# A change to a kernel

A Trainium2 kernel in raw Bass. Each change is traced through the code before it is run; then its result is given, and at the end why.

## The inputs

From the reference program:

~~~python
D_MODEL = 1024
BATCH = 1
SEQ = 512
DEPTH = 2
A_HEADS = 16
A_KV_HEADS = 4
A_HEAD_DIM = 64
A_REP = A_HEADS // A_KV_HEADS
IDX_HEADS = 8
IDX_DIM = 64
IDX_TOPK_MAX = 256
Q_BLOCK = 128
A_Q = A_HEADS * A_HEAD_DIM
A_KV = A_KV_HEADS * A_HEAD_DIM
A_IN = A_Q + 2 * A_KV + IDX_HEADS * IDX_DIM + IDX_DIM + IDX_HEADS
A_SPLITS = (A_Q, A_Q + A_KV, A_Q + 2 * A_KV, A_Q + 2 * A_KV + IDX_HEADS * IDX_DIM,
            A_Q + 2 * A_KV + IDX_HEADS * IDX_DIM + IDX_DIM)
B_HEADS = 4
B_DK = D_MODEL // 2 // B_HEADS
B_DV = D_MODEL // B_HEADS
B_GATE_RANK = 16
B_GATE_TAU = 16.0
B_CHUNK = 64
B_QK = B_HEADS * B_DK
B_V = B_HEADS * B_DV
B_IN = 2 * B_QK + 2 * B_V + B_GATE_RANK
B_SPLITS = (B_QK, 2 * B_QK, 2 * B_QK + B_V, 2 * B_QK + 2 * B_V)
D_FF = 4 * D_MODEL
ROPE_THETA = 500000.0
ROT_DIM = A_HEAD_DIM // 4
LN_EPS = 1e-5
RMS_EPS = 1e-6
DN_ALPHA = (2 * DEPTH) ** 0.25
DN_BETA = (8 * DEPTH) ** -0.25
N_A_LAYERS = (DEPTH + 1) // 2
N_B_LAYERS = DEPTH // 2
DEPTH_2 = 1
def setup_inputs(seed=0):
    out = dict(first_inputs(seed))
    for name, value in second_inputs(seed + 1).items():
        if name != "x":
            out[name + "_2"] = value
    return out
def setup_inputs(seed=0):
    import zlib
    import numpy as np
    out = dict(_drawn_inputs(seed))
    spreads = {}
    factors = {'b_b_a': 5.668,
     'b_g_norm': 8.0,
     'norm_mix_g_2': 8.0,
     'q_norm_g_2': 8.0,
     'k_norm_g_2': 8.0,
     'conv_b_2': 200.0,
     'mlstm_norm_g_2': 31.79,
     'norm_ffn_g_2': 11.503,
     'final_norm_g_2': 22.954}
    for name, (base, spread) in spreads.items():
        noise = np.random.default_rng([zlib.crc32(name.encode()), seed]).standard_normal(out[name].shape)
        drawn = base * np.exp(spread * noise) if base else spread * noise
        out[name] = jnp.asarray(drawn.astype(out[name].dtype))
    for name, factor in factors.items():
        out[name] = (out[name] * factor).astype(out[name].dtype)
    return out
~~~

## The kernel

This version passes the check below. Parts that the changes do not touch are left out, as marked.

~~~python
from contextlib import ExitStack
import numpy as np
import concourse.bass as bass
from concourse import mybir
F = mybir.dt.float32
R = mybir.dt.float32r
I32 = mybir.dt.int32
U8 = mybir.dt.uint8
ALU = mybir.AluOpType
ACT = mybir.ActivationFunctionType
AX = mybir.AxisListType.X
P = 128
T = 4
# ... lines 14 to 82 left out
        self.order, self.user, self.before = list(range(8)), [None] * 8, {}
# ... lines 84 to 88 left out
        self.before[name], self.user[b], self.of[name] = self.user[b], name, b
# ... lines 90 to 180 left out
                    elif q == (1 if n == 0 else 0):
                        plan_ada(16 + n)
            if n > 0:
                for c in range(2):
                    plan(mlp_w_down[i], (n - 1) * 512, 4, c * 512, 512)
    wa, wb, w2 = a_w_in[0], b_w_in[0], w_in_2[0]
    slots(0, 1)
    plan_tok(wa, 1536, 512)
    plan(wa, 0, 8, 2048, 72)
    plan_tok(wa, 1024, 512)
    plan_tok(wa, 0, 512)
    plan_tok(wa, 512, 512)
    slots(1, 0, 2, 3)
    mixed.append(len(chunks))
    plan_pair(a_w_o[0])
    plan_mlp(0)
    slots(1, 0)
    plan(wb, 0, 8, 0, 256)
    plan(wb, 0, 8, 256, 256)
    slot_of[len(chunks)] = 4
    chunks.append(([(wb[:, 3072:3088].rearrange("(k p) n -> p k n", p=P), 0, 16)], 8, 16))
    plan(wb, 0, 8, 512, 256)
    plan(wb, 0, 8, 768, 256)
    for n in range(4):
        plan_tok(wb, 1024 + 512 * n, 512)
    slots(1, 0, 2, 3)
    mixed.append(len(chunks))
    plan_pair(b_w_o[0])
    plan_mlp(1)
    slots(1, 0, 2)
    plan_tok(w2, 0, 512)
    for r0 in (0, 512):
        plan(w2, r0, 4, 512, 256)
        parts, nk, n = chunks[-1]
        gates = w2[r0:r0 + 512, 2816:2832].rearrange("(k p) n -> p k n", p=P)
        chunks[-1] = (parts + [(gates, n, 16)], nk, n + 16)
    slots(0, 1)
    for n in range(2):
        plan(w2, 0, 8, 768 + n * 256, 256)
    plan_tok(w2, 2304, 512)
    for n in range(2, 4):
        plan(w2, 0, 8, 768 + n * 256, 256)
    plan_tok(w2, 1792, 512)
    slots(0, 1, 2, 3)
    mixed.append(len(chunks))
    plan_pair(w_out_2[0])
    slots(1, 0)
    for n in range(len(FG) + 1):
        if n < len(FG):
            f0, nf = FG[n]
            for q in range(nf // 2):
                plan(w_gate_2[0], 0, 8, (f0 + 2 * q) * P, 256)
                plan(w_up_2[0], 0, 8, (f0 + 2 * q) * P, 256)
        if n > 0:
            f0, nf = FG[n - 1]
            for c in range(2):
                plan(w_down_2[0], f0 * P, nf, c * 512, 512)
    return chunks, slot_of, ada_of, mixed
def program(nc, x, positions, a_w_in, a_w_o, b_w_in, b_w_a2, b_b_a, b_g_norm, b_w_o, ln_mix_g, ln_mix_b,
            mlp_w_up, mlp_w_down, ln_mlp_g, ln_mlp_b, c_2, w_ada_2, b_ada_2, norm_mix_g_2, w_in_2, q_norm_g_2,
            k_norm_g_2, conv_w_2, conv_b_2, gate_b_2, mlstm_norm_g_2, w_out_2, norm_ffn_g_2, w_gate_2, w_up_2,
            w_down_2, final_norm_g_2, cst, lmask, cols, posn, out):
    ctx = ExitStack()
    with ctx:
        def sb(name, shape, dt=F):
            return ctx.enter_context(nc.sbuf_tensor(name, shape, dt))
        def sem(name):
            return ctx.enter_context(nc.semaphore(name))
        h = sb("h", [P, T, D])
        with nc.sbuf_tensor("xf", [P, 8192], F) as xf:
            pass
        xh = sb("xh", [P, 8, SEQ], R)
        xl = sb("xl", [P, 8, SEQ], R)
        raw = sb("raw", [P, NRAW, CH])
        wh = sb("wh", [P, NHL, CH], R)
        wl = sb("wl", [P, NHL, CH], R)
        with nc.sbuf_tensor("rz", [P, T, 1024], F) as rz:
            pass
        uh = sb("uh", [P, 2, 4, SEQ], R)
        with nc.sbuf_tensor("pl", [P, 8, SEQ], F) as pl:
# ... lines 261 to 266 stand in the diff
        stats = sb("stats", [P, T, 2, 6])
        mv = sb("mv", [P, T, 2])
        rsv = sb("rsv", [P, 64])
        rsy = sb("rsy", [P, 64])
        rsa = sb("rsa", [P, 64])
        rsh = sb("rsh", [P, 64])
        posi = sb("posi", [P, T], I32)
        rot = sb("rot", [P, 2, T, 16])
        iw = sb("iw", [P, T, 8])
        m8 = sb("m8", [P, 8])
        att = sb("att", [P, 3, 16, T])
        ssq = sb("ssq", [P, T, 4])
        ebl = sb("ebl", [P, 4, 4])
        s32 = sb("s32", [P, 16])
        root = sb("root", [P, 16])
        epsilon = sb("epsilon", [P, 2])
        q_rms = sb("q_rms", [P, 32])
        gg = sb("gg", [P, T, 16])
        g2_ = sb("g2_", [P, T, 16])
        acol = sb("acol", [P, 2, T, 4])
        ecol = sb("ecol", [P, 2, T, 4])
        den = sb("den", [P, 2, 2, 2])
        with nc.sbuf_tensor("A", [P, 13344], F) as A:
            pass
        wal = sb("wal", [P, 2, 128], R)
        sb("lead", [P, 1792])
        wh2 = sb("wh2", [P, CH], R)
        sb("gap", [P, 2048])
        wl2, wh3, wl3 = sb("wl2", [P, CH], R), sb("wh3", [P, CH], R), sb("wl3", [P, CH], R)
        bank = [ctx.enter_context(nc.psum_tensor(f"bank{i}", [P, 512], F)) for i in range(8)]
        sums = nc.dram_tensor("sums", (12, 2, T, P), F, kind="Internal").ap()
        rows_m = nc.dram_tensor("rows_m", (2, 4, SEQ), F, kind="Internal").ap()
        s_gemm = Signal(sem("s_gemm"))
        s_turn = Signal(sem("s_turn"))
        s_mm = Signal(sem("s_mm"))
        s_high = Signal(sem("s_high"))
        s_xhigh = Signal(sem("s_xhigh"))
        s_act = Signal(sem("s_act"))
        s_low = Signal(sem("s_low"))
        s_xlow = Signal(sem("s_xlow"))
        s_xhalf = Signal(sem("s_xhalf"))
        s_row = Signal(sem("s_row"))
        s_step = Signal(sem("s_step"))
        s_plow = Signal(sem("s_plow"))
        s_pool = Signal(sem("s_pool"))
        s_raw = [sem(f"s_raw{i}") for i in range(NRAW)]
        s_h = [sem(f"s_h{t}") for t in range(T)]
        s_in = sem("s_in")
        s_ident = sem("s_ident")
        s_first = sem("s_first")
        s_gb = sem("s_gb")
        s_sums = sem("s_sums")
        s_inv = [sem(f"s_inv{i}") for i in range(3)]
        s_inv_b = [sem(f"s_inv_b{i}") for i in range(2)]
        s_rows = sem("s_rows")
        s_maxima = [sem(f"s_maxima{i}") for i in range(4)]
        s_out = sem("s_out")
        signals = [s_gemm, s_turn, s_mm, s_high, s_xhigh, s_act, s_low, s_xlow, s_xhalf, s_row, s_step, s_plow, s_pool]
        G_WA2, G_M2, G_QK, G_FIN = 5, 9, 11, 12
        banks = Banks()
        chunks, slot_of, ada_of, mixed = weight_plan(a_w_in, a_w_o, b_w_in, b_w_o, mlp_w_up, mlp_w_down, w_ada_2, w_in_2, w_out_2,
                                            w_gate_2, w_up_2, w_down_2)
        slots = [(wh[:, 0], wl[:, 0]), (wh[:, 1], wl[:, 1]), (wh2, wl2), (wh3, wl3), (wal[:, 0], wal[:, 1])]
        last_in, slot_before = {}, {}
        for i, slot in slot_of.items():
            slot_before[i] = last_in.get(slot)
            last_in[slot] = i
        lent = {i: key for i0, key in zip(mixed, ("o1", "o2", "o3")) for i in (i0 + 2, i0 + 3)}
        pool_low = (5, 6, 7, 8, 9)
        def low_of(i):
            return (s_plow if i in pool_low else s_low).at(i)
        def landed(i):
            return s_raw[i % NRAW], 16 * sum(len(chunks[k][0]) for k in range(i % NRAW, i + 1, NRAW))
        def col(n, width):
            return small[:, n:n + width]
        ident = C[:, C_ID:C_ID + P]
        ones = C[:, C_ONE:C_ONE + P]
        CB = C[:, C_CB:C_CB + P]
        CBT = C[:, C_CBT:C_CBT + P]
        BADA, GNC, MNC = col(576, 48), col(624, 8), col(640, 4)
        BA, CC, GM, GF, CVB = col(0, 4), col(8, 8), col(16, 8), col(24, 8), col(72, 8)
        CW = col(32, 40).rearrange("p (w k) -> p w k", k=8)
        GB = col(80, 16)
        SH1, SC1, SH2, SC2 = col(96, 8), col(104, 8), col(112, 8), col(120, 8)
        GC1, GC2 = col(240, 8), col(248, 8)
        mod_cols = [SH1, SC1, GC1, SH2, SC2, GC2]
        LNC = {(n, i): col(256 + 16 * j + 8 * i, 8) for j, n in enumerate(("mg", "mb", "fg", "fb")) for i in range(2)}
        CS1, CS2 = col(128, 8), col(136, 8)
        ln_rs = small[:, 144:148]
        mrs = small[:, 632:636]
        cond = small[:, 232:240]
        rs = small[:, 216:232]
        sqj = small[:, 320:576]
        gqn, gkn = col(320, 64), col(384, 64)
        small_loads = [(posi[:, :], posn), (A[:, 12288:13312], lmask), (col(0, 80), cols[:, 0:80]), (col(256, 64), cols[:, 80:144]),
                       (GNC, cols[:, 192:200]), (MNC, cols[:, 200:204]), (BADA, cols[:, 144:192]),
                       (GB, gate_b_2[0].partition_broadcast(P))]
        small_loads.insert(0, (C[:, P:C_END], cst[:, P:C_END]))
        S0 = (s_in, 16 * len(small_loads))
        acc = A[:, 4096:6144]
        mid = [A[:, 12288:12800], A[:, 12800:13312]]
        ada_rows = A[:, 12288:12800]
        quarter = [A[:, 12288 + 256 * i:12544 + 256 * i] for i in range(4)]
        def span(p):
            return slice(256 * p, 256 * p + 256) if p < 2 else slice(P * p, P * p + P)
        AFF = [(t, q) for t in range(T) for q in range(2)]
        rb = A[:, 0:2048].rearrange("p (n s) -> p n s", n=4)
        pf = small[:, 148:152]
        ang = small[:, 152:184]
        nn = small[:, 184:216]
        a3 = ang.rearrange("p (t k) -> p t k", t=T)
        n3 = nn.rearrange("p (t k) -> p t k", t=T)
        cosd, sind = rot[:, 0, :, :], rot[:, 1, :, :]
        qT = A[:, 0:4096].rearrange("p (j s) -> p j s", j=8)
        iqT = A[:, 0:2048].rearrange("p (j s) -> p j s", j=4)
        ikT = A[:, 2048:2560].rearrange("p (j s) -> p j s", j=1)
        kT = A[:, 4096:6144].rearrange("p (j s) -> p j s", j=4)
        vt = A[:, 6144:7168].rearrange("p (t n) -> p t n", t=T)
        bias = A[:, 7168:9216].rearrange("p (t n) -> p t n", t=T)
        tmp = A[:, 9216:11264].rearrange("p (t n) -> p t n", t=T)
        kd = A[:, 11264:13312].rearrange("p (t n) -> p t n", t=T)
        kd1 = gb[:, 1536:2048].rearrange("p (t n) -> p t n", t=T)
        ikf = A[0:72, 11264:11776]
        picked = gb[:, 1024:1536]
        rel = [A[:, 11264 + 512 * i:11776 + 512 * i] for i in range(4)]
        PB1 = [rz[:, i // 2, 512 * (i % 2):512 * (i % 2) + 512] for i in range(8)]
        LAG = 2
        B_UNITS, B_OUT, B_MEM, ANY = (0, 1, 2, 3, 5), (4,), (6, 7), range(8)
        DIVIDED = {"A": 7, "B": 4}
# ... lines 396 to 402 stand in the diff
        gq = A[:, 0:2048].rearrange("p (h s) -> p h s", h=4)
        gk_ = A[:, 2048:4096].rearrange("p (h s) -> p h s", h=4)
        gv = A[:, 4096:8192].rearrange("p (t n) -> p t n", t=T)
        bb = A[:, 8192:10240].rearrange("p (h s) -> p h s", h=4)
        wb = [A[:, 10240 + 512 * i:10752 + 512 * i].rearrange("p (h s) -> p h s", h=4) for i in range(4)]
        ATs = [v.rearrange("p (h s) -> p h s", h=4) for v in (A[:, 12288:12800], A[:, 12800:13312], gb[:, 0:512], gb[:, 512:1024])]
        ST = gb[:, 1024:2048].rearrange("p (h n) -> p h n", h=4)
        zz = A[:, 4096:6144].rearrange("p (h s) -> p h s", h=4)
        z2 = A[:, 6144:8192].rearrange("p (h s) -> p h s", h=4)
        alow = A[0:16, 12288:12800]
        UNITS = [(c, n) for c in range(4) for n in range(8)]
        def xn(t):
            return A[:, 4096 + (t % 2) * 1024:5120 + (t % 2) * 1024]
        ym = A[:, 0:2048].rearrange("p (t n) -> p t n", t=T)
        qT2 = A[:, 2048:4096].rearrange("p (j s) -> p j s", j=4)
# ... lines 418 to 429 stand in the diff
        Db = [rzf[:, 3072:3584], rzf[:, 3584:4096], C[:, C_RC:C_RC + 512]]
        PTs = [xf[:, 2048 * i:2048 * i + 2048].rearrange("p (b s) -> p b s", b=T) for i in range(2)]
        STm = [xf[:, 4096 + 2048 * i:6144 + 2048 * i].rearrange("p (b s) -> p b s", b=T) for i in range(2)]
        PB2 = [pl[:, 4 + i] for i in range(4)]
        Mb = [raw[:, 0, 512 * i:512 * i + 512] for i in range(4)]
        SCL = 128.0 ** -0.5
        MEM = [(hh, d) for hh in range(4) for d in range(2)]
        CELLS = [(m, t) for m in range(len(MEM)) for t in range(T)]
        def keys(m, t):
            return (t * P, SEQ) if MEM[m][1] == 0 else (0, (t + 1) * P)
        def others(m, t):
            return ((t + 1) * P, SEQ) if MEM[m][1] == 0 else (0, t * P)
        OFF = [cell for cell in CELLS if others(*cell)[1] > others(*cell)[0]]
        def maxima(m):
            return s_maxima[m % 4], 16 * (m // 4 + 1)
        def maxima_read(m):
            return s_act.at(("Db", m, T - 2 if MEM[m][1] == 0 else T - 1))
        G1, G2 = A[:, 4096:5120], A[:, 5120:6144]
        fg = gb[:, 0:1024]
        mo = [gb[:, 1024:1536], gb[:, 1536:2048]]
        def xo(t):
            return A[:, (t % 2) * 1024:(t % 2) * 1024 + 1024]
        facc = A[:, 8192:12288].rearrange("p (t n) -> p t n", t=T)
        ub = A[:, 0:4096].rearrange("p (i s) -> p i s", i=8)
        dst_name = {"m2": "xn", "o3": "xo"}
        CORNERS = [(0, 0), (1, 0), (0, 1), (1, 1), (2, 0), (2, 1), (3, 0), (3, 1)]
        def tensor_program(pe):
            w = Waits(pe)
            cur = Cursor(chunks, ada_of)
            jobs, summed = [], []
            def skip(i):
                pass
            def parts(i):
                nk, ncol = chunks[i][1:3]
                H, L = (v[:, 0:nk * ncol].rearrange("p (k n) -> p k n", k=nk) for v in slots[slot_of[i]])
                return H, L, nk, ncol
            def turn(key, src, nt, ready):
                for j in range(nt):
                    b = banks.take((key, j))
                    w.wait_ge(*banks.free((key, j), s_act.sem))
                    w.wait_ge(*ready)
                    for t in range(T):
                        step = pe.transpose(bank[b][:, t * P:(t + 1) * P], src[:, t, j * P:(j + 1) * P], ident)
                    step.then_inc(*s_turn.up((key, j)))
            def gemm_tok(key, n, x_key, ticks=0, last_ticks=None, after=None, before=None, x_ready=None, among=ANY):
                for t in range(T):
                    banks.take((key, t), True, among)
                k0 = 0
                while k0 < 8:
                    if k0 and last_ticks is not None:
                        drain(jobs)
                        ticks = last_ticks
                    i = cur.take(skip)
                    H, L, nk, ncol = parts(i)
                    assert ncol == n, (ncol, n)
                    for t in range(T):
                        if before and k0 == 0:
                            before(t)
                        w.wait_ge(*(low_of(i) if i else s_low.at("first")))
                        o = bank[banks.of[key, t]][:, 0:n]
                        if k0 == 0:
                            w.wait_ge(*banks.free((key, t), s_act.sem))
                        for k in range(nk):
                            kk = k0 + k
                            if k == nk // 2:
                                w.wait_ge(*low_of(i))
                            w.wait_ge(*s_xlow.at(x_ready(t, kk) if x_ready else (x_key, kk)))
                            X, Y = xh[:, kk, t * P:(t + 1) * P], xl[:, kk, t * P:(t + 1) * P]
                            pe.matmul(o, X, H[:, k, :], start=kk == 0, stop=False)
                            pe.matmul(o, X, L[:, k, :], start=False, stop=False)
                            step = pe.matmul(o, Y, H[:, k, :], start=False, stop=kk == 7)
                        names = [(key, t)] if k0 + nk == 8 else []
                        if t == T - 1:
                            names.append(("chunk", i))
                        step.then_inc(*s_gemm.up(*names))
                        if k0 + nk == 8:
                            banks.drop((key, t))
                            if after:
                                after(t)
                        tick(jobs, ticks)
# ... lines 510 to 797 left out
            for t in range(1, T):
                n = P * (t + 1)
                for hh in range(8):
                    half = slice(64 * (hh % 2), 64 * (hh % 2) + 64)
                    b = banks.take(("index", t, hh))
                    w.wait_ge(*banks.free(("index", t, hh), s_act.sem))
                    w.wait_ge(*s_act.at(("iqT", 3)))
                    w.wait_ge(*s_act.at(("ikT2", 0)))
                    pe.matmul(bank[b][:, 0:n], iqT[half, hh // 2, t * P:(t + 1) * P], ikT[half, 0, 0:n],
                              start=True, stop=True).then_inc(*s_mm.up(("index", t, hh)))
# ... lines 808 to 930 left out
                turn_row("x4", t, xn(t), s_act.at(("xn", t)))
            i = [cur.take(skip), cur.take(skip)]
            for t in range(T):
                if t > 1:
                    turn_alone("x4", t, xn(t), s_act.at(("xn", t)))
                b = banks.take(("q2", t))
                w.wait_ge(*banks.free(("q2", t), s_act.sem))
                for k in range(8):
                    H, L = parts(i[k // 4])[0:2]
                    w.wait_ge(*low_of(i[k // 4]))
                    w.wait_ge(*s_xlow.at(("x4", 0 if t < 2 else t, k)))
                    X, Y = xh[:, k, t * P:(t + 1) * P], xl[:, k, t * P:(t + 1) * P]
                    pe.matmul(bank[b][:, :], X, H[:, k % 4, :], start=k == 0, stop=False)
                    pe.matmul(bank[b][:, :], X, L[:, k % 4, :], start=False, stop=False)
                    step = pe.matmul(bank[b][:, :], Y, H[:, k % 4, :], start=False, stop=k == 7)
                step.then_inc(*s_gemm.up(("q2", t), *([("chunk", n) for n in i] if t == T - 1 else [])))
            def gates(d):
                for name, src, c0 in (("gi", gg, 8 * d), ("gf", g2_, 8 * d + 4)):
                    b = banks.take((name, d))
                    w.wait_ge(*banks.free((name, d), s_act.sem))
                    w.wait_ge(*s_step.at("lf"))
                    for t in range(T):
                        step = pe.transpose(bank[b][0:4, t * P:(t + 1) * P], src[:, t, c0:c0 + 4], ident)
                    step.then_inc(*s_turn.up((name, d)))
            def gate_columns(d):
                p = slice(32 * d, 32 * d + 4)
                ir, fr = A[p, 0:512], A[p, 512:1024]
                b = banks.take(("gc", d))
                w.wait_ge(*banks.free(("gc", d), s_act.sem))
                w.wait_ge(*s_step.at(("gn", d)))
                for t in range(T):
                    pe.transpose(bank[b][:, t * 4:t * 4 + 4], ir[:, t * P:(t + 1) * P], ident[p, p])
                    step = pe.transpose(bank[b][:, 16 + t * 4:20 + t * 4], fr[:, t * P:(t + 1) * P], ident[p, p])
                step.then_inc(*s_turn.up(("gc", d)))
            def b_ready(hd):
                return [s_act.at(("qT2", 3)), s_act.at(("kT2", 1)), s_act.at(("k2", T - 1))]
            heads = attend("B", PB2, PTs, qT2, kT2, lambda kb, g: v2[:, kb, g * 64:g * 64 + 64], 8, 4, False, b_ready)
            def small_jobs():
                for step in range(32):
                    if step == 10:
                        turn("qT2", tm, 4, s_step.at("rope q"))
                    if step in (17, 18):
                        gates(step - 17)
                    if step == 20:
                        turn("kT2", kd2, 2, s_step.at("rope k"))
                    if step in (28, 30):
                        gate_columns((step - 28) // 2)
                    if step in (28, 30):
                        next(heads)
                    yield
            jobs.append(small_jobs())
            gemm_tok("k2", 272, "x4", 1)
            for n in range(2):
                gemm_T(("conv", n), "x4", 1)
            gemm_tok("og", 512, "x4", 1)
            for n in range(2, 4):
                gemm_T(("conv", n), "x4", 1)
            gemm_tok("v2", 512, "x4", 1, among=range(4, 8))
            drain(jobs)
            busy = ["heads"]
            def until_done(heads):
                yield from heads
                busy.clear()
            def memory():
                def score(m, t):
                    hh = MEM[m][0]
                    c0, c1_ = keys(m, t)
                    b = banks.take(("S", m, t), False, B_MEM if busy else ANY)
                    w.wait_ge(*banks.free(("S", m, t), s_act.sem))
                    w.wait_ge(*s_act.at(("conv", 7)))
                    pe.matmul(bank[b][:, 0:c1_ - c0], mqk[:, 4 + hh, t * P:(t + 1) * P], mqk[:, hh, c0:c1_],
                              start=True, stop=True).then_inc(*s_mm.up(("S", m, t)))
                def outcome(m, tt):
                    hh, d = MEM[m]
                    b = banks.take(("hm", m, tt), False, B_MEM if busy else ANY)
                    w.wait_ge(*banks.free(("hm", m, tt), s_act.sem))
                    w.wait_ge(*s_step.at(("ST", m, T - 1)))
                    w.wait_ge(*s_act.at(("v2", T - 1)))
                    w.wait_ge(*s_step.at("vx1"))
                    for t in (2 * tt, 2 * tt + 1):
# ... lines 1011 to 1017 stand in the diff
                    for t in range(T):
                        yield
                        if m < len(MEM):
                            score(m, t)
                        if m and t % 2 == 0:
                            outcome(m - 1, t // 2)
            side_by_side(until_done(heads), memory(), jobs)
            UH, UL = (v[:, :, :, :].rearrange("p a f s -> p (a f) s") for v in (uh, ul))
            def u_ready(k):
                return s_xlow.at(("B", "o", k) if k < 4 else ("ymT", k - 4))
            def first_column(c, i):
                for t in range(T):
                    banks.take(("o3", t, c), True)
                H, L, nk, ncol = parts(i)
                w.wait_ge(*low_of(i))
                for k in range(nk):
                    w.wait_ge(*u_ready(k))
                    for t in range(T):
                        o = bank[banks.of["o3", t, c]][:, :]
                        if k == 0:
                            w.wait_ge(*banks.free(("o3", t, c), s_act.sem))
                        X, Y = UH[:, k, t * P:(t + 1) * P], UL[:, k, t * P:(t + 1) * P]
                        pe.matmul(o, X, H[:, k, :], start=k == 0, stop=False)
                        pe.matmul(o, X, L[:, k, :], start=False, stop=False)
                        step = pe.matmul(o, Y, H[:, k, :], start=False, stop=False)
                step.then_inc(*s_gemm.up(("chunk", i)))
            first_column(0, cur.take(skip))
            for n, gc in enumerate((GC1, GC2)):
                for c in range(2):
                    b = banks.take(("G", n, c))
                    w.wait_ge(*banks.free(("G", n, c), s_act.sem))
                    w.wait_ge(*s_step.at(("mod", 2)))
                    for j in range(4):
                        kk = 4 * c + j
                        step = pe.matmul(bank[b][:, j * P:(j + 1) * P], gc[:, kk:kk + 1].broadcast_to([P, P]), ident,
                                         start=True, stop=True)
                    step.then_inc(*s_mm.up(("G", n, c)))
            for j in range(4):
                b = banks.take(("ymT", j))
                w.wait_ge(*banks.free(("ymT", j), s_act.sem))
                for t in range(T):
                    w.wait_ge(*s_step.at(("ym", t)))
                    step = pe.transpose(bank[b][:, t * P:(t + 1) * P], ym[:, t, j * P:(j + 1) * P], ident)
                step.then_inc(*s_turn.up(("ymT", j)))
            first_column(1, cur.take(skip, 2))
            cross("o3", UH, UL, 4, u_ready, 4, False, "x5", [("gate", 0, 0), ("upg", 0, 0)], xo, lambda t: s_act.at(("xo", t)))
            for n in range(len(FG) + 1):
                if n < len(FG):
                    for q in range(1 if n == 0 else 0, FG[n][1] // 2):
                        gemm_T(("gate", n, q), "x5")
                        gemm_T(("upg", n, q), "x5")
                if n > 0:
                    down("m3", n - 1, FG[n - 1][1], n == len(FG))
            assert cur.used == len(chunks), (cur.used, len(chunks))
        def scalar_program(act):
            w = Waits(act)
            cur = Cursor(chunks, ada_of)
            jobs = []
            def high(i):
                if i in ada_of:
                    return
                n = chunks[i][1] * chunks[i][2]
                if i == 0:
                    w.wait_ge(s_first, 16)
                    act.activation(wh[:, 0, 0:n // 2], raw[:, 0, 0:n // 2], ACT.Copy).then_inc(*s_high.up("first"))
                    w.wait_ge(*landed(i))
                    act.activation(wh[:, 0, n // 2:n], raw[:, 0, n // 2:n], ACT.Copy).then_inc(*s_high.up(i))
                    return
                w.wait_ge(*landed(i))
                if slot_before[i] is not None:
                    w.wait_ge(*s_gemm.at(("chunk", slot_before[i])))
                if lent.get(i) == "o1":
                    w.wait_ge(*s_mm.at(("A", "o", 7, 1)))
                    if slot_of[i] == 3:
                        w.wait_ge(*s_xlow.at(("A", "o", 7)))
                elif lent.get(i) == "o2":
                    w.wait_ge(*s_turn.at(("y", "row", T - 1)))
                elif lent.get(i) == "o3":
                    w.wait_ge(*s_mm.at(("hm", len(MEM) - 1, 1)))
                act.activation(slots[slot_of[i]][0][:, 0:n], raw[:, i % NRAW, 0:n], ACT.Copy).then_inc(*s_high.up(i))
# ... lines 1098 to 1290 left out
            for t in range(1, T):
                n = P * (t + 1)
                for hh in range(8):
                    w.wait_ge(*s_mm.at(("index", t, hh)))
                    if n_rel > 3:
                        w.wait_ge(*s_step.at(("index", n_rel - 4)))
                    act.activation(rel[n_rel % 4][:, 0:n], bank[banks.of["index", t, hh]][:, 0:n], ACT.Relu,
                                   scale=0.125).then_inc(*s_act.up(("index", t, hh)))
                    banks.read["index", t, hh] = s_act.at(("index", t, hh))
# ... lines 1300 to 1449 left out
            def gates(d):
# ... lines 1451 to 1456 left out
                copy_to(("gf", d), Mr[d], bank[banks.of.get(("gf", d), 0)][0:4, :])
# ... lines 1458 to 1471 left out
            def small_jobs():
                for step in range(32):
# ... lines 1474 to 1476 left out
                    if step == 8:
                        w.wait_ge(*s_act.at(("k2", T - 1)))
                        act.activation(sq_k, kd2[:, :, :], ACT.Square).then_inc(*s_act.up("sq k"))
# ... lines 1480 to 1500 left out
            def evict_k2(t, ps):
                kk = kd2[:, t, :].rearrange("p (g q k) -> p g q k", g=2, q=2)
# ... lines 1503 to 1523 left out
            def evict_v2(t, ps):
                w.wait_ge(*s_step.at("rope k"))
                copy_to(("v2", t), vx[:, t, :, 0:128], ps.rearrange("p (h n) -> p h n", h=4))
# ... lines 1527 to 1534 left out
            def memory():
                def decay(m, t):
                    n = OFF.index((m, t))
                    hh, d = MEM[m]
# ... lines 1539 to 1543 left out
                    act.activation(Db[n % 3][:, 0:o1 - o0], Mb[m % 4][:, o0:o1], ACT.Exp, bias=acol[:, d, t, hh:hh + 1],
# ... lines 1545 to 1554 left out
                def squares(m, tt):
                    hh = MEM[m][0]
                    for t in (2 * tt, 2 * tt + 1):
                        w.wait_ge(*s_step.at(("hm", m, t)))
                        w.wait_ge(*s_act.now())
                        act.activation(sqj[:, 128:256], ym[:, t, hh * P:(hh + 1) * P], ACT.Square,
                                       accum_out=ssq[:, t, hh:hh + 1]).then_inc(*s_act.up(("hsq", t, hh)))
# ... lines 1562 to 1639 left out
        def vector_program(dve):
# ... lines 1641 to 1980 left out
            for t in range(1, T):
                n = P * (t + 1)
                s_ = bias[:, t, 0:n]
                for hh in range(8):
                    r, w_ = rel[n_rel % 4], iw[:, t, hh:hh + 1]
                    w.wait_ge(*s_act.at(("index", t, hh)))
                    if hh == 0:
# ... lines 1988 to 2249 left out
            def gates(d):
# ... lines 2251 to 2257 left out
                dve.tensor_tensor_scan(rv(fr), onerow, rv(Mr[d]), 0.0, ALU.mult, ALU.add).then_inc(*s_step.up())
# ... lines 2259 to 2262 left out
                dve.tensor_tensor_scan(rv(Mr[d]), rv(ir), rv(ir), 0.0, ALU.max, ALU.max).then_inc(*s_step.up(("Mr", d)))
                w.wait_ge(*s_step.now())
                dve.tensor_tensor(fr, fr, Mr[d], ALU.add).then_inc(*s_step.up(("gn", d)))
# ... lines 2266 to 2271 left out
            rope_k = norm_rope("k", kd2.rearrange("p t (g k) -> p t g k", k=64), sq_k.rearrange("p t (g k) -> p t g k", k=64),
                               4, gkn, tab, s32[:, 0:16])
            def small_jobs():
                for step in range(32):
# ... lines 2276 to 2294 left out
                    if step == 19:
                        dve.memset(vx[:, :, :, 128:130], 1.0).then_inc(*s_step.up("vx1"))
# ... lines 2297 to 2319 left out
            def memory():
                def weigh(m, t):
# ... lines 2322 to 2324 left out
                    S, q = STm[m % 2], slice(t * P, (t + 1) * P)
# ... lines 2326 to 2338 left out
                def divide(m, tt):
                    hh, d = MEM[m]
# ... lines 2341 to 2343 left out
                    dve.tensor_tensor(dn, dn, ecol[:, d, 2 * tt:2 * tt + 2, hh], ALU.max).then_inc(*s_step.up())
# ... lines 2345 to 2348 left out
                    for t in (2 * tt, 2 * tt + 1):
                        o = (t % 2) * 256
                        yv = ym[:, t, hh * P:(hh + 1) * P]
# ... lines 2352 to 2372 left out
            for t in range(T):
                z = gb[:, t * 512:(t + 1) * 512]
                w.wait_ge(*s_act.at(("oz", t)))
                for hh in range(4):
                    yv = ym[:, t, hh * P:(hh + 1) * P]
                    dve.scalar_tensor_tensor(yv, yv, rs[:, 4 * t + hh:4 * t + hh + 1], z[:, hh * P:(hh + 1) * P], ALU.mult,
# ... lines 2379 to 2485 left out
        def gpsimd_program(pool):
# ... lines 2487 to 2523 left out
                pool.tensor_tensor(pl[:, j], pl[:, j], inv[j % 3], ALU.mult).then_inc(*s_pool.up(("A", "div", j)))
# ... lines 2525 to 2552 left out
            def heads():
                for u in range(8 * T // 2 + LAG + DIVIDED["B"] + 2):
                    g = u - LAG - DIVIDED["B"]
                    if g >= 0 and g % T == T - 1 and g < 8 * T // 2:
# ... lines 2557 to 2559 left out
                        pool.tensor_tensor(pl[:, j], pl[:, j], inv_b[j % 2], ALU.mult).then_inc(*s_pool.up(("B", "div", j)))
                    yield
            def memory():
                def masked(m):
                    hh, d = MEM[m]
# ... lines 2565 to 2567 left out
                    pool.tensor_tensor(Dd[m % 2], acol[:, d, :, hh].unsqueeze(2).broadcast_to([P, T, P]),
# ... lines 2569 to 2583 left out
        def sync_program(sp):
# ... lines 2585 to 2595 left out
            def spread(key, j):
                q = j if key == "A" else 8 + j
                bufs, arrived = (inv, s_inv) if key == "A" else (inv_b, s_inv_b)
# ... lines 2599 to 2609 left out
            def spread_maxima(m):
                hh, d = MEM[m]
# ... lines 2612 to 2614 left out
                sp.dma_start(Mb[m % 4], rows_m[d, hh].partition_broadcast(P)).then_inc(s_maxima[m % 4], 16)
# ... lines 2616 to 2624 left out
            for i in range(NRAW, len(chunks)):
# ... lines 2626 to 2630 left out
                if i == mixed[2] + 1:
                    for d in range(2):
                        w.wait_ge(*s_step.at(("Mr", d)))
                        sp.dma_start(rows_m[d], Mr[d]).then_inc(s_rows, 16)
# ... lines 2635 to 2697 left out
~~~

## The check

Each version is built for the chip and then run in the instruction-level simulator with its race detector on. The run must end, and the outputs must be finite and agree with the reference within bounds. A version can fail by a data race, a semaphore race, a deadlock, NaN or inf, wrong values, a read of memory that it has not written, or a refusal by the build. The simulator fills memory that was never written with NaN and refuses most reads of bytes that still belong to an earlier tile.

## Change 1, to the kernel above

~~~diff
--- before.py
+++ after.py
@@ -261,6 +261,7 @@
             pass
         ul = sb("ul", [P, 2, 4, SEQ], R)
         C = sb("C", [P, C_END])
+        sb("margin", [P, 24])
         LM = sb("LM", [P, 8 * P], U8)
         gb = sb("gb", [P, 2048])
         small = sb("small", [P, 648])
@@ -396,7 +397,7 @@
         INVERTED = {"A": 0, "B": 1}
         inv = [tmp[:, i] for i in range(3)]
         rows_inv = [tmp[0:8, 3, P * i:P * i + P] for i in range(4)]
-        inv_b = [A[:, 11808:12320], A[:, 12320:12832]]
+        inv_b = [A[:, 12032:12544], A[:, 12544:13056]]
         rows_b = small[0:8, 320:448]
         PT1 = [kd, gb[:, :].rearrange("p (t n) -> p t n", t=T)]
         wa2 = A[0:16, 2048:2560]
@@ -418,12 +419,12 @@
         kT2 = A[:, 4096:5120].rearrange("p (j s) -> p j s", j=2)
         v2 = A[:, 5120:5632].rearrange("p (t n) -> p t n", t=T)
         mqk = A[:, 5632:9728].rearrange("p (j s) -> p j s", j=8)
-        vx = A[:, 9728:11808].rearrange("p (t h n) -> p t h n", t=T, h=4)
+        vx = A[:, 9728:12032].rearrange("p (t h n) -> p t h n", t=T, h=4)
         tm = A[:, 0:2048].rearrange("p (t n) -> p t n", t=T)
         tm2 = A[:, 8192:10240].rearrange("p (t n) -> p t n", t=T)
         sq_k = A[:, 10240:11264].rearrange("p (t n) -> p t n", t=T)
-        kd2 = A[:, 11808:12832].rearrange("p (t n) -> p t n", t=T)
-        Mr = [A[32 * d:32 * d + 4, 12832:13344] for d in range(2)]
+        kd2 = A[:, 12032:13056].rearrange("p (t n) -> p t n", t=T)
+        Mr = [A[32 * d:32 * d + 4, 1536:2048] for d in range(2)]
         rzf = rz[:, :, :].rearrange("p t n -> p (t n)")
         pads = [rzf[:, 2048 + 514 * i:2564 + 514 * i] for i in range(3)]
         Dd = [rzf[:, 2048 + 512 * i:2560 + 512 * i].rearrange("p (t q) -> p t q", t=T) for i in range(2)]
@@ -1011,7 +1012,7 @@
                         src = list(range(0, t + 1) if d == 0 else range(t, T))
                         o = (t % 2) * 256
                         for q in src:
-                            step = pe.matmul(bank[b][:, o:o + 130], STm[m % 2][:, q, t * P:(t + 1) * P], vx[:, q, hh, :],
+                            step = pe.matmul(bank[b][:, o:o + 130], STm[m % 2][:, q, t * P:(t + 1) * P], vx[:, q, hh, 0:130],
                                              start=q == src[0], stop=q == src[-1])
                     step.then_inc(*s_mm.up(("hm", m, tt)))
                 for m in range(len(MEM) + 1):
~~~

### Trace

1. The diff, in order.
 - `sb("margin", [P, 24])` is added between `C` and `LM`: 96 bytes per partition, never accessed.
 - `inv_b` moves from A 11808:12832 to 12032:13056.
 - `vx` grows from 9728:11808 to 9728:12032.
 - `kd2` moves from 11808:12832 to 12032:13056.
 - `Mr` moves from 12832:13344 to 1536:2048, on partitions 0:4 and 32:36.
 - The `hm` matmul reads `vx[:, q, hh, 0:130]` in place of the whole last dim.

2. Margin. It shifts everything after `C` by 96 bytes. C_END and NRAW are left out, so no total can be formed, and growth is small. 96 is a multiple of 4, so fp32 element alignment holds. The overlay after `A` (`wal`, `lead`, `wh2`, ...) moves together with A, because A is freed and those tensors follow at the same start.

3. Shape of `vx`. 2304 columns over 4 x 4 give n = 144; the old 2080 gave 130. Writers: `copy_to(("v2", t), vx[:, t, :, 0:128], ...)` and `dve.memset(vx[:, :, :, 128:130], 1.0)`. Reader: `0:130`. Does the reader meet unwritten columns? For t=0, h=0 it reads 9728:9858; for t=3, h=3 it starts at 9728+1728+432 = 11888 and ends at 12018. Columns 130:144 of each group are never read. The output `bank[b][:, o:o + 130]` still has 130 columns: 0:130 and 256:386, inside one bank. Written and read widths agree.

4. `vx` against its neighbours. It ends at 12032, where `kd2` and `inv_b` begin. `sq_k` (10240:11264) and part of `tm2` lay under it before and still do; `evict_v2` keeps `w.wait_ge(*s_step.at("rope k"))`. The new tail 11808:12032 formerly held the first 224 columns of `kd2` and is now vacated by it. No overlap between the two arises.

5. `kd2` and `inv_b`. Both ranges shift by 224, so `inv_b[0]` still covers kd2 tiles 0 and 1, and `inv_b[1]` tiles 2 and 3; waits that guarded reuse guard the same pair. Does the new end 13056 hit something live? `quarter` and `ada_rows` (12288:13312) are used by the preceding layers, whose result feeds x4 and so the k2 eviction; `quarter` is used again for x5. Old `Mr` at 12832 would have collided, but it moved. The slots allocated after A: with CH = 2048, as `Mb` in `raw[:, 0]` suggests, `wl3` covers 10240:12288 and meets `inv_b[0]` before and after the change; its "o3" high write waits on the last `hm`. The set of pairs is unchanged.

6. `Mr` at 1536:2048: what lies there? `tm` tile 3 and `ym` tile 3. `lead` is never accessed, and slot 4 stops at column 256.
 Could `copy_to(("gf", d), Mr[d], ...)` overwrite `tm` while it is still read? On PE, `turn("qT2", tm, 4, ...)` runs at step 10, gates at 17 and 18. The Trainium skill states that matmuls complete in program order, and a transpose is one. The copy consumes the gf transposes' bank, so all qT2 transposes have finished by then; those had waited for "rope q". `ir` and `fr` at A 0:1024 already rely on the same order. They do not overlap 1536:2048.

7. Could `ym[:, 3]` be written while `Mr` is still needed? Its readers are the DVE scan and `fr + Mr[d]`, earlier on the same queue, with `("gn", d)` leading to the PE columns, and `sp.dma_start(rows_m[d], Mr[d]).then_inc(s_rows, 16)`. The ym write follows `("hm", m, tt)`; that matmul waits for `("ST", m, T - 1)`; the weights use `Db`; the Exp behind them reads `Mb`; `Mb` is loaded from `rows_m[d, hh]`. For m=0, d=0, the off cells (0,0), (0,1), (0,2) all go through this chain before divide(0, 1) touches tile 3. Is Mr[1] also read by then? The wait on `s_rows` is left out; two DMAs share `s_rows`, so only the full 32 identifies either one, as the skill warns, and 32 covers both. The chain then closes for both halves and for every later m.

8. Remaining exposure: the address of `onerow` and the scratch used by `norm_rope("k", ...)` are left out. An overlap with 1536:2048 there is not shown by any printed line.

9. Weighing. The riskiest new access is the ym tile-3 write over `Mr`; the chain `rows_m` -> `Mb` -> `Db` -> ST -> hm orders it. The widened vx is read only where written. The forecast is a pass, with doubt from the unseen scratch addresses and the space total.

Verdict before the run: it passes the check (chance of passing: 77 in 100).

### Result

The version passed the check.

## Why change 1 passed

A near version failed with a data race:

~~~text
RaceCondition: Single-core race (core 0)
WRITE(A) without proper synchronization with prior op READ(A) which is DVE instruction #1397, but this WRITE is only synchronized with DVE instructions through #1367.
Prior Instruction I-14650 : DVE TensorTensor out=[dt.float32@A_set+11008:[[13344, 128], [32, 8], [1, 16]]] in=[dt.float32@A_set+12816:[[13344, 128], [32, 8], [1, 16]], dt.float32@rz_set+448:[[4096, 128], [0, 4], [32, 2], [1, 16]]] op=AluOpType.mult  update:S[s_step]++1
[cut]
~~~

From that version to this one:

~~~diff
--- before.py
+++ after.py
@@ -425,5 +425,5 @@
         sq_k = A[:, 10240:11264].rearrange("p (t n) -> p t n", t=T)
         kd2 = A[:, 12032:13056].rearrange("p (t n) -> p t n", t=T)
-        Mr = [A[32 * d:32 * d + 4, 12832:13344] for d in range(2)]
+        Mr = [A[32 * d:32 * d + 4, 1536:2048] for d in range(2)]
         rzf = rz[:, :, :].rearrange("p t n -> p (t n)")
         pads = [rzf[:, 2048 + 514 * i:2564 + 514 * i] for i in range(3)]
~~~

`kd2` now covers A 12032:13056. The old `Mr` began at 12832, where `kd2` used to end, so the passing kernel kept them disjoint. Left there, `Mr` would cover kd2 columns 12832:13056, 224 of tile 3's 256.

The near version shows this. Its prior read is a DVE multiply at A+12816 with `[32, 8], [1, 16]`, reaching 13056: kd2 tile 3. Its output, A+11008, is `sq_k` tile 3. Seven of the eight 16-wide groups lie inside the old `Mr`. The cut message names no writer; likely it is `copy_to(("gf", d), Mr[d], ...)`, ordered with DVE only through #1367 against #1397. In the printed lines `gates` runs at steps 17 and 18, while `turn("kT2", kd2, 2, s_step.at("rope k"))` comes at 20, so none holds the copy behind that read.

At `A[32 * d:32 * d + 4, 1536:2048]` the earlier tenant is `tm` tile 3. Its transposes are issued at step 10, before the gf transposes whose bank the copy reads. The Trainium skill's TensorE page says matmuls complete in program order, and makes a transpose a matmul. The later tenant, `ym` tile 3, follows the `rows_m`, `Mb`, `Db`, ST, hm chain. The deciding rule, that an overwrite must be ordered after earlier reads, comes from the message.

On a chip. No chip run of this version is shown, and a pass in the simulator leaves that open.

The trace in hindsight. No step's conclusion proves false, but step 5 is loose on `wl3`: the "o3" wait on the last `hm` stands before the write to `slots[slot_of[i]][0]`, which for slot 3 is `wh3`, and the write to `wl3` itself is left out. Steps 5 and 6 decided it: step 5 says "Old `Mr` at 12832 would have collided", which is the near version's fault, and the passing version lacks it; step 6 orders the new place behind the `tm` transposes. Step 9 ranked the `ym` write first, which step 7 had closed; the demonstrated risk was the gf copy.

Left-out lines carried part of it: the wait before the gf copy in step 6, the `s_rows` wait in step 7, the scratch and `onerow` in step 8, and CH and the tenants before x4 in step 5. The pass settles the space total left open in step 2 and, for the simulator only, the unseen overlaps in step 8.

To carry over. When a view inside a shared buffer is widened or shifted, recompute the range of every neighbouring view, and for any view moved out of the way trace the last reads of the new place's earlier tenant and the first write of its next one.
